# A change to a kernel

A Trainium2 kernel in raw Bass. Each change is traced through the code before it is run; then its result is given, and at the end why.

## The inputs

From the reference program:

~~~python
D_MODEL = 1024
BATCH = 1
SEQ = 256
DEPTH = 1
GRID_W = 64
NA_HEADS = 8
NA_HEAD_DIM = 64
NA_ROWS = 8
NA_COLS = 16
SWA_Q_HEADS = 8
SWA_KV_HEADS = 2
SWA_HEAD_DIM = 64
SWA_WINDOW = 128
SWA_BLOCK = 128
ROPE_THETA = 10000.0
N_EXPERTS = 32
TOP_K = 4
D_FF_EXPERT = 1024
SWIGLU_LIMIT = 7.0
SWIGLU_ALPHA = 1.702
EXPERT_BLOCK = 256
RMS_EPS = 1e-5
NA_WIDTH = NA_HEADS * NA_HEAD_DIM
SWA_Q_WIDTH = SWA_Q_HEADS * SWA_HEAD_DIM
SWA_KV_WIDTH = SWA_KV_HEADS * SWA_HEAD_DIM
IN_SIZES = (NA_WIDTH, NA_WIDTH, NA_WIDTH, SWA_Q_WIDTH, SWA_KV_WIDTH, SWA_KV_WIDTH, D_MODEL, D_MODEL)
D_IN = sum(IN_SIZES)
IN_SPLITS = tuple(int(v) for v in np.cumsum(IN_SIZES)[:-1])
kernel_name = 'hybrid_natten_swa_moe_encoder'
_drawn_inputs = setup_inputs
def setup_inputs(seed: int = 0) -> dict:
    key = jax.random.key(seed)
    ks = jax.random.split(key, 18)
    f32 = jnp.float32
    def nrm(k, shape, scale):
        return jax.random.normal(k, shape, f32) * scale
    return {
        'x': nrm(ks[0], (BATCH, SEQ, D_MODEL), 1.0),
        'norm1_g': 1.0 + nrm(ks[1], (DEPTH, D_MODEL), 0.02),
        'w_in': nrm(ks[2], (DEPTH, D_MODEL, D_IN), D_MODEL ** -0.5),
        'b_in': nrm(ks[3], (DEPTH, D_IN), 0.02),
        'na_rpb': nrm(ks[4], (DEPTH, NA_HEADS, 2 * NA_ROWS - 1, 2 * NA_COLS - 1), 0.5),
        'swa_sinks': nrm(ks[5], (DEPTH, SWA_Q_HEADS), 1.0),
        'w_up_a': nrm(ks[6], (DEPTH, NA_WIDTH, D_MODEL), NA_WIDTH ** -0.5),
        'w_up_b': nrm(ks[7], (DEPTH, SWA_Q_WIDTH, D_MODEL), SWA_Q_WIDTH ** -0.5),
        'w_out': nrm(ks[8], (DEPTH, D_MODEL, D_MODEL), D_MODEL ** -0.5),
        'norm2_g': 1.0 + nrm(ks[9], (DEPTH, D_MODEL), 0.02),
        'w_router': nrm(ks[10], (DEPTH, D_MODEL, N_EXPERTS), D_MODEL ** -0.5),
        'b_router': nrm(ks[11], (DEPTH, N_EXPERTS), 0.01),
        'w1': nrm(ks[12], (DEPTH, N_EXPERTS, D_MODEL, 2 * D_FF_EXPERT), D_MODEL ** -0.5),
        'b1': nrm(ks[13], (DEPTH, N_EXPERTS, 2 * D_FF_EXPERT), 0.02),
        'w2': nrm(ks[14], (DEPTH, N_EXPERTS, D_FF_EXPERT, D_MODEL), D_FF_EXPERT ** -0.5),
        'b2': nrm(ks[15], (DEPTH, N_EXPERTS, D_MODEL), 0.02),
        'final_g': 1.0 + nrm(ks[16], (D_MODEL,), 0.02),
    }
def setup_inputs(seed=0):
    import zlib
    import numpy as np
    out = dict(_drawn_inputs(seed))
    spreads = {}
    factors = {'swa_sinks': 64.0,
     'b1': 14.988,
     'b2': 17.365,
     'final_g': 23.39,
     'norm1_g': 3.84,
     'norm2_g': 4.646,
     'b_router': 5.13}
    for name, (base, spread) in spreads.items():
        noise = np.random.default_rng([zlib.crc32(name.encode()), seed]).standard_normal(out[name].shape)
        drawn = base * np.exp(spread * noise) if base else spread * noise
        out[name] = __import__('jax').numpy.asarray(drawn.astype(out[name].dtype))
    for name, factor in factors.items():
        out[name] = (out[name] * factor).astype(out[name].dtype)
    return out
~~~

## The kernel

This version passes the check below. Parts that the changes do not touch are left out, as marked.

~~~python
from contextlib import ExitStack
import numpy as np
import concourse.bass as bass
from concourse import mybir
F32 = mybir.dt.float32
BF16 = mybir.dt.bfloat16
I32 = mybir.dt.int32
ALU = mybir.AluOpType
ACT = mybir.ActivationFunctionType
AX = mybir.AxisListType
P = 128
D = 1024
T = 256
MT = T // P
KD = D // P
GRID_W, ROWS, NA_ROWS, NA_COLS = 64, 4, 8, 16
HEADS, DH = 8, 64
NA_W = HEADS * DH
KV_HEADS = 2
WINDOW = 128
THETA = 10000.0
E, TOPK, FF = 32, 4, 1024
LIMIT, ALPHA, EPS = 7.0, 1.702, 1e-5
D_IN = 3 * NA_W + NA_W + 2 * KV_HEADS * DH + 2 * D
SCALE = DH ** -0.5
CW = 256
SLOT_F = 2048
SLOTS = 12
N_IN = D_IN // CW
N_UP = 4
N_OUT = D // CW
PRE = N_IN + N_UP + N_OUT
W1_CH, W2_CH = D // P, FF // (2 * P)
HELD = 9
HELD_EARLY = 5
CAP = 64
OVER = 16
OVER_MAX = T * TOPK // (CAP + 1)
NBC = E + OVER
DR = 6
RPB_W = 2 * NA_COLS - 1
RPB = (2 * NA_ROWS - 1) * RPB_W
NEG = -1.0e30
FAR = 4096.0
_W_KEPT = [("ident", P), ("before", P), ("slot", P), ("over", OVER), ("expert", 1)]
_W_ATTN = [("rot", P), ("dup", 2 * P), ("dup_rot", 2 * P), ("cos", T), ("sin", T), ("na_mask", GRID_W),
           ("swa_mask", MT * T)]
KEPT_W, ATTN_W = (sum(w for _, w in part) for part in (_W_KEPT, _W_ATTN))
CONST = {}
# ... lines 50 to 53 left out
CONST_W = _at
# ... lines 55 to 76 left out
    first = np.clip(col - NA_COLS // 2, 0, GRID_W - NA_COLS)[:, None]
# ... lines 78 to 89 left out
    def __init__(self, eng, sem):
        self.eng, self.sem, self.base, self.n = eng, sem, 0, 0
    def link(self, ins):
        ins.then_inc(self.sem, 1)
        self.n += 1
        self.eng.wait_ge(self.sem, self.base + self.n)
def build_block(nc, consts, x_in, norm1_g, w_in, b_in, na_rpb, swa_sinks, w_up_a, w_up_b, w_out,
                norm2_g, w_router, b_router, w1, b1, w2, b2, final_g, out):
    with ExitStack() as ctx:
        def sb(name, shape, dt=F32):
            return ctx.enter_context(nc.sbuf_tensor(name, shape, dt))
        def sem(name):
            return ctx.enter_context(nc.semaphore(name))
# ... lines 103 to 105 left out
        h2 = hT[:].rearrange("p k t -> p (k t)").rearrange("p (m d) -> p m d", m=MT)
# ... lines 107 to 109 left out
        def attn_buf(n):
            left[0] += n
            return arena[:, left[0] - n:left[0]]
        def late_buf(n):
            right[0] -= n
            return arena[:, right[0]:right[0] + n]
# ... lines 116 to 122 left out
        cut = lambda a, n: work[:, a:a + n]
# ... lines 124 to 145 left out
        b2_sb = tables[0:E, 2 * FF:2 * FF + D]
# ... lines 147 to 152 left out
        g2_b = sb("g2_b", [P, D])
# ... lines 154 to 156 left out
        ones = sb("ones", [P, P])
# ... lines 158 to 162 left out
        rstd = sb("rstd", [P, 3, MT])
# ... lines 164 to 177 left out
        place = sb("place", [P, MT, NBC])
        share = sb("share", [P, MT, NBC])
        is_exp = sb("is_exp", [E, NBC])
        shareT, placeT = rtmp[0:E, 0, :], rtmp[0:E, 1, :]
        extra = sb("extra", [E, 4])
        from_j = sb("from_j", [E, OVER])
        sel_off = sb("sel_off", [E, OVER])
        ctrl = sb("ctrl", [1, OVER + 1], I32)
        b1_pick = sb("b1_pick", [E, CAP])
        bank = ctx.enter_context(nc.psum_tensor("bank", [P, 8, 512], F32))
# ... lines 188 to 195 left out
        route_landed, expert_bias_landed = sem("route_landed"), sem("expert_bias_landed")
# ... lines 197 to 199 left out
        pool_step = sem("pool_step")
        ones_set, ssq_act = sem("ones_set"), sem("ssq_act")
        msq_ready, rstd_ready, h_ready = sem("msq_ready"), sem("rstd_ready"), sem("h_ready")
# ... lines 203 to 210 left out
        h2_ready, x2T_done, x2T_ready = sem("h2_ready"), sem("x2T_done"), sem("x2T_ready")
        logT_done, logT_ready, log_done = sem("logT_done"), sem("logT_ready"), sem("log_done")
        top_ready, top_exp, chosen_ready, count_done = sem("top_ready"), sem("top_exp"), sem("chosen_ready"), sem("count_done")
        place_ready, extra_ready, start_done = sem("place_ready"), sem("extra_ready"), sem("start_done")
        tr_done, tr_ready, list_done, ctrl_ready = sem("tr_done"), sem("tr_ready"), sem("list_done"), sem("ctrl_ready")
        pick_ready, pick_g_ready, b1_pick_ready = sem("pick_ready"), sem("pick_g_ready"), sem("b1_pick_ready")
        xg_done, xg_ready, xgT_done, xgT_ready = sem("xg_done"), sem("xg_ready"), sem("xgT_done"), sem("xgT_ready")
        gate_ready, sigm_ready, hid_ready = sem("gate_ready"), sem("sigm_ready"), sem("hid_ready")
        hidT_done, hidT_ready = sem("hidT_done"), sem("hidT_ready")
        scatT_done, scatT_ready, down_ready, scatter_done = sem("scatT_done"), sem("scatT_ready"), sem("down_ready"), sem("scatter_done")
        sum_started = sem("sum_started")
        y_done, out_ready, out_stored = sem("y_done"), sem("out_ready"), sem("out_stored")
        def C(name):
            at = CONST[name]
            if at.start < KEPT_W:
                return cst[:, at]
            return attn_cst[:, at.start - KEPT_W:at.stop - KEPT_W]
        def slot_of(chunk):
            return chunk % SLOTS
        def landings(chunk):
            return 16 * (chunk // SLOTS + 1)
        def expert_slot(c):
            return slot_of(PRE + c), landings(PRE + c)
        BLK = W1_CH + W2_CH
        assert BLK == SLOTS and N_IN * CW == D_IN
        UNITS = HEADS
        GATE_C = 9
        ROPE_C = GATE_C
        UNIT_C = [4, 6, 7, 8, 11, 12, 13, 14]
        TURN_C = [6, 7, 8, 9, 12, 13, 14, 15]
        unit_at = lambda table, c: table.index(c) if c in table else None
        LAST_PLAIN = TURN_C[-1]
        BS, BT, BO, BK = 3, 5, 7, 2
        BG, BU, BX, BH = 4, 5, 6, 7
        def from_right(v):
            v = v.rearrange("p (r c) -> p r c", c=GRID_W)
            return bass.AP(v.tensor, v.offset + GRID_W - 1, [list(d) for d in v.ap[:2]] + [[-1, GRID_W]])
        def bcast(v, at, n):
            return bass.AP(v.tensor, at, [[0, P], [1, n]])
        block = ctx.enter_context(nc.Block())
        @block.sync
        def _(sp):
# ... lines 253 to 259 left out
            def chunk_source(n):
                if n < N_IN:
                    return w_in[0, :, n * CW:(n + 1) * CW].rearrange("(k p) n -> p k n", p=P)
                n -= N_IN
                if n < N_UP:
                    w = (w_up_a, w_up_b)[n % 2]
                    return w[0, :, n // 2 * 512:(n // 2 + 1) * 512].rearrange("(k p) n -> p k n", p=P)
                n -= N_UP
                return w_out[0, :, n * CW:(n + 1) * CW].rearrange("(k p) n -> p k n", p=P)
            for n in range(PRE):
# ... lines 270 to 287 left out
                if n == 8:
                    sp.dma_start(g2_b[:], bcast(norm2_g, 0, D)).then_inc(route_landed, 16)
                    sp.dma_start(wr[:], w_router[0].rearrange("(k p) e -> p k e", p=P)).then_inc(route_landed, 16)
                    sp.dma_start(br_b[:], bcast(b_router, 0, E)).then_inc(route_landed, 16)
                if n == PRE - 2:
                    sp.wait_ge(scores_done, UNITS)
                    sp.dma_start(b1_sb, b1[0]).then_inc(expert_bias_landed, 16)
                    sp.dma_start(b2_sb, b2[0]).then_inc(expert_bias_landed, 16)
            def chunk_of_w2(e, c, dst):
                r0 = (c - W1_CH) * 2 * P
                src = w2[0, bass.ds(e, 1), r0:r0 + 2 * P, :].rearrange("e (j p) n -> p (e j) n", p=P)
                return sp.dma_start(dst.rearrange("p (j n) -> p j n", j=2), src)
            def load_held(first, last):
                for n in range(first, last):
                    chunk_of_w2(E - HELD + n, BLK - 1, held[:, n, :]).then_inc(held_landed, 16)
            def load_expert(e, blk, has_held=False):
                one = bass.ds(e, 1)
                for c in range(BLK - 1 if has_held else BLK):
                    sp.wait_ge(chunk_used, blk * BLK + PRE + c - SLOTS + 1)
                    s = expert_slot(c)[0]
                    if c < W1_CH:
                        src = w1[0, one, c * P:(c + 1) * P, :].rearrange("e p n -> p (e n)")
                        sp.dma_start(ring[:, s, :], src).then_inc(landed[s], 16)
                    else:
                        chunk_of_w2(e, c, ring[:, s, :]).then_inc(landed[s], 16)
# ... lines 313 to 316 left out
            load_held(HELD_EARLY, HELD - 1)
            sp.wait_ge(h2_ready, MT)
            sp.wait_ge(sum_started, 1)
            load_held(HELD - 1, HELD)
# ... lines 321 to 323 left out
            with sp.Fori(E - HELD, E) as blk:
                load_expert(blk, blk, has_held=True)
            sp.wait_ge(ctrl_ready, 1)
            n_over = sp.value_load(ctrl[0:1, OVER:OVER + 1], min_val=0, max_val=OVER_MAX)
            with sp.If(n_over > 0):
# ... lines 329 to 334 left out
            for m in range(MT):
                sp.wait_ge(out_ready, m + 1)
                sp.dma_start(out[0, m * P:(m + 1) * P, :], h2[:, m, :]).then_inc(out_stored, 16)
            sp.wait_ge(out_stored, 16 * MT)
        @block.gpsimd
        def _(pool):
            pool.memset(ones[:], 1.0).then_inc(ones_set, 1)
            pool.memset(zeros[:], 0.0).then_inc(ones_set, 1)
            pool.memset(minus_half[:], -0.5).then_inc(pool_step, 1)
            pool.wait_ge(pool_step, 1)
            def power(n, tiles, count):
                pool.wait_ge(msq_ready, count)
                pool.tensor_tensor(rstd[:, n, tiles], msq[:, n, tiles], minus_half[:, tiles], ALU.pow).then_inc(rstd_ready, 1)
            power(0, slice(0, 1), 1)
            power(0, slice(1, 2), 2)
            pool.wait_ge(bias_landed, 16 * 2 * HEADS)
            pool.wait_ge(consts_landed, 16)
            for hd in range(HEADS):
                v = na_bias[:, hd, :].rearrange("p (a c) -> p a c", c=GRID_W)
                mask = C("na_mask").rearrange("p (o c) -> p o c", o=1).to_broadcast([P, DR, GRID_W])
                pool.tensor_tensor(v, v, mask, ALU.add).then_inc(masked_bias, 1)
            power(1, slice(0, MT), 3)
            power(2, slice(0, 1), 4)
            power(2, slice(1, 2), 5)
        @block.tensor
        def _(pe):
            pe.wait_ge(ident_landed, 16)
            pe.wait_ge(vec_landed, 48)
            pe.transpose(bank[:, 4, 0:n_vec], vec_rows[0:n_vec, :], C("ident")[0:n_vec, 0:n_vec]).then_inc(vec_done, 1)
            for m in range(MT):
                pe.wait_ge(h_ready, m + 1)
# ... lines 366 to 412 left out
            def turn_probs(u):
                pe.wait_ge(prob_ready, u + 1)
                if u:
                    pe.wait_ge(probT_ready, u)
                if u == 4:
                    pe.wait_ge(rope_ready, 1)
                for i in range(2):
                    for kt in range(2):
                        for qt in range(MT):
                            last = pe.transpose(bank[:, BT + i, kt * T + qt * P:kt * T + (qt + 1) * P],
                                                prob[u % 2][:, i, qt, kt * P:(kt + 1) * P], C("ident"))
                last.then_inc(probT_done, 1)
# ... lines 425 to 437 left out
            def rotate():
                pe.wait_ge(consts_landed, 16)
                pe.wait_ge(proj_read_dve, GATE_C)
                pe.wait_ge(o_ready, 4)
                for b in range(4):
                    pe.matmul(half_(BT + b // 2)[:, b % 2, :], C("rot"), qbT[:, b, :], start=True, stop=True)
                for g in range(KV_HEADS):
                    pe.matmul(half_(BO)[:, g, :], C("dup")[:, g * P:(g + 1) * P], kraw[:], start=True, stop=True)
                    last = pe.matmul(half_(BK)[:, g, :], C("dup_rot")[:, g * P:(g + 1) * P], kraw[:],
                                     start=True, stop=True)
                last.then_inc(rope_done, 1)
# ... lines 449 to 470 left out
            LOG = 7
            def router(n):
                pe.wait_ge(x2_ready, n + 1)
                dst = half_(4 + n % 2)
                if n >= 2:
                    pe.wait_ge(x2T_ready, n - 1)
                for j in range(2):
                    for m in range(MT):
                        last = pe.transpose(dst[:, j, m * P:(m + 1) * P], x[:, m, n * CW + j * P:n * CW + (j + 1) * P],
                                            C("ident"))
                last.then_inc(x2T_done, 1)
            def router_product(n):
                pe.wait_ge(x2T_ready, n + 1)
                for k in range(2 * n, 2 * n + 2):
                    last = pe.matmul(bank[0:E, LOG, 0:T], wr[:, k, :], x2T[:, k, :], start=k == 0, stop=k == KD - 1)
                if n == N_OUT - 1:
                    last.then_inc(logT_done, 1)
            pe.wait_ge(route_landed, 48)
            for n in range(N_OUT):
                c = N_IN + N_UP + n
# ... lines 491 to 506 left out
            def start_sum(m):
                for a in range(2):
                    last = pe.matmul(bank[:, 2 * m + a, :], C("ident"), x[:, m, a * 512:(a + 1) * 512],
                                     start=True, stop=False, skip_group_check=True)
                return last
# ... lines 512 to 526 left out
            start_sum(1).then_inc(sum_started, 1)
            def gather():
                for m in range(MT):
                    for a in range(2):
                        last = pe.matmul(bank[CAP * a:CAP * (a + 1), BX, :], pick[:, m, :],
                                         h2[:, m, a * 512:(a + 1) * 512], start=m == 0, stop=m == 1)
                last.then_inc(xg_done, 1)
            def turn(dst, src, n, done):
                for j in range(n):
                    last = pe.transpose(quarter(dst)[:, j, :], src(j), C("ident"))
                last.then_inc(done, 1)
            turn_gathered = lambda: turn(BX, lambda j: xg[:, j * P:(j + 1) * P], 4, xgT_done)
            pe.wait_ge(pick_ready, 1)
            pe.wait_ge(h2_ready, MT)
            gather()
            pe.wait_ge(xg_ready, 1)
            turn_gathered()
            def add_b2():
                for m in range(MT):
                    for a in range(2):
                        pe.matmul(bank[:, 2 * m + a, :], shareT[:, m * P:(m + 1) * P], b2_sb[:, a * 512:(a + 1) * 512],
                                  start=False, stop=False, skip_group_check=True)
            def list_blocks():
                pe.wait_ge(extra_ready, 1)
                pe.wait_ge(xgT_ready, 2)
                pe.wait_ge(down_ready, 1)
                pe.matmul(bank[0:E, BX, 0:1], C("before")[0:E, 0:E], extra[:, 0:1], start=True, stop=True).then_inc(start_done, 1)
                pe.wait_ge(tr_ready, 1)
                for m in range(MT):
                    pe.transpose(bank[0:E, BH, m * P:(m + 1) * P], share[:, m, 0:E], C("ident"))
                    last = pe.transpose(bank[0:E, BH, (2 + m) * P:(3 + m) * P], place[:, m, 0:E], C("ident"))
                last.then_inc(tr_done, 1)
                pe.wait_ge(tr_ready, 2)
                over = is_exp[:, E:NBC]
                for m in range(MT):
                    tok = slice(m * P, (m + 1) * P)
                    pe.matmul(bank[:, BX, m * OVER:(m + 1) * OVER], placeT[:, tok], over, start=True, stop=False)
                    pe.matmul(bank[:, BX, m * OVER:(m + 1) * OVER], ones[0:E, :], sel_off[:], start=False, stop=True)
                    pe.matmul(bank[:, BX, (2 + m) * OVER:(3 + m) * OVER], shareT[:, tok], over, start=True, stop=True)
                pe.matmul(bank[0:1, BX, 4 * OVER:5 * OVER], C("expert")[0:E, :], over, start=True, stop=True)
                pe.matmul(bank[0:1, BX, 5 * OVER:5 * OVER + 1], extra[:, 0:1], ones[0:E, 0:1],
                          start=True, stop=True).then_inc(list_done, 1)
                add_b2()
                pe.wait_ge(ctrl_ready, 1)
            def scatter():
                for m in range(MT):
                    for a in range(2):
                        rows = slice(CAP * a, CAP * (a + 1))
                        last = pe.matmul(bank[:, 2 * m + a, :], scatT[rows, m * P:(m + 1) * P], down_s[rows, :],
                                         start=False, stop=False, skip_group_check=True)
                last.then_inc(scatter_done, 1)
            def expert_block(b, first=False):
                pe.wait_ge(b1_pick_ready, b + 1)
                pe.wait_ge(scatT_ready, b + 1)
                parts = [(BG, 0), (BG, 1), (BU, 0), (BU, 1)]
                for q, (bk, a) in enumerate(parts):
                    pe.matmul(bank[CAP * a:CAP * (a + 1), bk, :], b1_pick[:], b1_sb[:, q * 512:(q + 1) * 512],
                              start=True, stop=False)
                if not first:
                    pe.wait_ge(down_ready, b)
                    pe.wait_ge(scatT_ready, b + 1)
                    scatter()
                pe.wait_ge(xgT_ready, b + 1)
                for k in range(W1_CH):
                    s, count = expert_slot(k)
                    pe.wait_ge(landed[s], b * 16 + count)
                    kT = xgT[:, (k % 4) * P + k // 4 * CAP:(k % 4) * P + (k // 4 + 1) * CAP]
                    for q, (bk, a) in enumerate(parts):
                        last = pe.matmul(bank[CAP * a:CAP * (a + 1), bk, :], kT, ring[:, s, q * 512:(q + 1) * 512],
                                         start=False, stop=k == W1_CH - 1)
                    last.then_inc(chunk_used, 1)
                pe.wait_ge(pick_ready, b + 2)
                gather()
                pe.wait_ge(hid_ready, b + 1)
                turn(BH, lambda j: hid[:, j * P:(j + 1) * P], 4, hidT_done)
                pe.wait_ge(pick_g_ready, b + 1)
                turn(BU, lambda m: pick_g[:, m, :], MT, scatT_done)
                pe.wait_ge(xg_ready, b + 2)
                turn_gathered()
                pe.wait_ge(hidT_ready, b + 1)
                for f in range(2 * W2_CH):
                    s, count = expert_slot(W1_CH + f // 2)
                    if f % 2 == 0:
                        pe.wait_ge(landed[s], b * 16 + count)
                    fT = hidT[:, (f % 4) * P + f // 4 * CAP:(f % 4) * P + (f // 4 + 1) * CAP]
                    for a in range(2):
                        last = pe.matmul(bank[CAP * a:CAP * (a + 1), BH, :], fT,
                                         ring[:, s, f % 2 * D + a * 512:f % 2 * D + (a + 1) * 512],
                                         start=f == 0, stop=f == 2 * W2_CH - 1)
                    if f % 2:
                        last.then_inc(chunk_used, 1)
                if first:
                    list_blocks()
            pe.sem_inc(scatT_done, 1)
            pe.sem_inc(scatter_done, 1)
            pe.wait_ge(expert_bias_landed, 32)
            expert_block(0, first=True)
            with pe.Fori(1, E) as b:
                expert_block(b)
            n_over = pe.value_load(ctrl[0:1, OVER:OVER + 1], min_val=0, max_val=OVER_MAX)
            with pe.If(n_over > 0):
                with pe.Fori(0, OVER_MAX) as j:
                    with pe.If(j < n_over):
                        expert_block(j + E)
                    pe.nop()
                pe.nop()
            pe.wait_ge(down_ready, n_over + E)
            pe.wait_ge(scatT_ready, n_over + (E + 1))
            scatter()
            for m in range(MT):
# ... lines 637 to 641 left out
        def _(dve):
            ch = Chain(dve, dve_step)
            def norm1():
                dve.wait_ge(x_landed[0], 16)
                ch.link(dve.tensor_tensor_reduce(out=h[:, 0, :], in0=x[:, 0, :], in1=x[:, 0, :], scale=1.0, scalar=0.0,
                                                 op0=ALU.mult, op1=ALU.add, accum_out=ssq[:, 0, 0:1]))
                for m in range(MT):
                    if m == 1:
                        dve.wait_ge(ssq_act, 1)
                    dve.tensor_scalar(msq[:, 0, m:m + 1], ssq[:, 0, m:m + 1], 1.0 / D, EPS,
                                      ALU.mult, ALU.add).then_inc(msq_ready, 1)
                    dve.wait_ge(rstd_ready, m + 1)
                    dve.tensor_scalar(h[:, m, :], x[:, m, :], rstd[:, 0, m:m + 1], None, ALU.mult).then_inc(h_ready, 1)
            dve.wait_ge(ones_set, 2)
            norm1()
# ... lines 657 to 689 left out
            def rotary():
                two = lambda n: C(n).rearrange("p (o t) -> p o t", o=1).to_broadcast([P, 2, T])
                dve.wait_ge(rope_done, 1)
                for b in range(2):
                    q = qbT[:, 2 * b:2 * b + 2, :]
                    dve.tensor_tensor(rtmp[:], half_(BT + b), two("sin"), ALU.mult)
                    ch.link(dve.tensor_tensor(q, q, two("cos"), ALU.mult))
                    ch.link(dve.tensor_tensor(q, q, rtmp[:], ALU.add))
                dve.tensor_tensor(rtmp[:], half_(BO), two("cos"), ALU.mult)
                ch.link(dve.tensor_tensor(rtmp2[:], half_(BK), two("sin"), ALU.mult))
                dve.tensor_tensor(kbT, rtmp[:], rtmp2[:], ALU.add).then_inc(rope_ready, 1)
# ... lines 701 to 723 left out
            def softmax_back(u):
                s = prob[u % 2]
                dve.wait_ge(exp_ready, u + 1)
                if u >= 4:
                    ch.link(dve.tensor_tensor(den[:], den[:], e_sink[:], ALU.add))
                ch.link(dve.reciprocal(den[:], den[:]))
                for i in range(2):
                    inv = den[:, i, :].rearrange("p (m o) -> p m o", o=1).to_broadcast([P, MT, T])
                    last = dve.tensor_tensor(s[:, i, :, :], s[:, i, :, :], inv, ALU.mult)
                last.then_inc(prob_ready, 1)
            def read_output(u):
                dve.wait_ge(o_done, u + 1)
                dst, src = oT[:, u, :], bank[:, BO, 0:T]
                if u < 4:
                    dst, src = dst.rearrange("p (r c) -> p r c", c=GRID_W), from_right(src)
                dve.tensor_copy(dst, src).then_inc(o_ready, 1)
# ... lines 740 to 766 left out
                dve.tensor_tensor(xs, xs, half_(n), ALU.add).then_inc(x2_ready, 1)
            dve.wait_ge(x2_ready, N_OUT)
            dve.wait_ge(ssq_act, 2)
            ch.link(dve.tensor_reduce(ssq[:, 1, :], ssq_part[:].rearrange("p n m -> p m n"), AX.X, ALU.add))
            dve.tensor_scalar(msq[:, 1, :], ssq[:, 1, :], 1.0 / D, EPS, ALU.mult, ALU.add).then_inc(msq_ready, 1)
            dve.wait_ge(route_landed, 48)
            dve.wait_ge(logT_done, 1)
            dve.tensor_copy(logT, bank[0:E, 7, 0:T]).then_inc(logT_ready, 1)
            dve.wait_ge(rstd_ready, 3)
            dve.wait_ge(log_done, 1)
            for m in range(MT):
                last = dve.scalar_tensor_tensor(out=logit[:, m, :], in0=bank[:, 6, m * E:(m + 1) * E],
                                                scalar=rstd[:, 1, m:m + 1], in1=br_b[:], op0=ALU.mult, op1=ALU.add)
            ch.link(last)
            for m in range(MT):
# ... lines 782 to 790 left out
                                              ALU.mult, ALU.add)
            ch.link(last)
            ch.link(dve.scalar_tensor_tensor(out=equal[:], in0=nth[:], scalar=float(TOPK), in1=equal[:],
                                             op0=ALU.is_le, op1=ALU.mult))
            dve.tensor_tensor(chosen[:], above[:], equal[:], ALU.add).then_inc(chosen_ready, 1)
            dve.memset(place[:, :, E:NBC], -1.0)
            for m in range(MT):
                dve.scalar_tensor_tensor(out=h2[:, m, :], in0=x[:, m, :], scalar=rstd[:, 1, m:m + 1], in1=g2_b[:],
                                         op0=ALU.mult, op1=ALU.mult).then_inc(h2_ready, 1)
            dve.wait_ge(chosen_ready, 1)
            dve.wait_ge(rank_done, 1)
            rank = bank[:, 5, 0:MT * E].rearrange("p (m e) -> p m e", m=MT)
            ch.link(dve.scalar_tensor_tensor(out=place[:, :, 0:E], in0=rank, scalar=FAR, in1=chosen[:],
                                             op0=ALU.add, op1=ALU.mult))
            dve.tensor_scalar(place[:, :, 0:E], place[:, :, 0:E], -FAR, None, ALU.add).then_inc(place_ready, 1)
            dve.wait_ge(place_ready, 1)
            dve.wait_ge(kept_consts_landed, 16)
            def make_pick(col):
                for m in range(MT):
                    last = dve.tensor_scalar(pick[:, m, :], C("slot")[:, 0:CAP], place[:, m, col], None, ALU.is_equal)
                last.then_inc(pick_ready, 1)
            def make_b1_pick(col):
                dve.tensor_copy(b1_pick[:], is_exp[:, col].to_broadcast([E, CAP])).then_inc(b1_pick_ready, 1)
            make_pick(bass.ds(0, 1))
            ch.link(dve.tensor_copy(is_exp[:, 0:E], C("ident")[0:E, 0:E]))
# ... lines 816 to 821 left out
            ch.link(dve.tensor_tensor(share[:, :, 0:E], share[:, :, 0:E], inv, ALU.mult))
            def count_blocks():
                dve.wait_ge(count_done, 1)
                count = bank[0:E, BH, 0:1]
                dve.tensor_scalar(extra[:, 1:2], count, float(CAP), None, ALU.is_gt)
                ch.link(dve.tensor_scalar(extra[:, 2:3], count, float(2 * CAP), None, ALU.is_gt))
                dve.tensor_scalar(extra[:, 3:4], count, float(3 * CAP), None, ALU.is_gt)
                ch.link(dve.tensor_tensor(extra[:, 1:2], extra[:, 1:2], extra[:, 2:3], ALU.add))
                dve.tensor_tensor(extra[:, 0:1], extra[:, 1:2], extra[:, 3:4], ALU.add).then_inc(extra_ready, 1)
            def list_blocks():
                dve.wait_ge(start_done, 1)
                over = is_exp[:, E:NBC]
                ch.link(dve.tensor_copy(extra[:, 1:2], bank[0:E, BX, 0:1]))
                ch.link(dve.tensor_scalar(from_j[:], C("over")[0:E, :], extra[:, 1:2], None, ALU.subtract))
                dve.tensor_scalar(sel_off[:], from_j[:], 0.0, None, ALU.is_ge)
                ch.link(dve.tensor_scalar(over, from_j[:], extra[:, 0:1], None, ALU.is_lt))
                ch.link(dve.tensor_tensor(over, over, sel_off[:], ALU.mult))
                ch.link(dve.tensor_scalar(from_j[:], from_j[:], 1.0, -float(CAP), ALU.add, ALU.mult))
                dve.tensor_tensor(sel_off[:], from_j[:], over, ALU.mult).then_inc(tr_ready, 1)
                dve.wait_ge(tr_done, 1)
                dve.tensor_copy(shareT, bank[0:E, BH, 0:T])
                dve.tensor_copy(placeT, bank[0:E, BH, T:2 * T]).then_inc(tr_ready, 1)
                dve.wait_ge(list_done, 1)
                lists = bank[:, BX, 0:4 * OVER].rearrange("p (a m j) -> p a m j", a=2, m=MT)
                dve.tensor_copy(place[:, :, E:NBC], lists[:, 0])
                dve.tensor_copy(share[:, :, E:NBC], lists[:, 1])
                dve.tensor_copy(ctrl[:], bank[0:1, BX, 4 * OVER:5 * OVER + 1]).then_inc(ctrl_ready, 1)
                dve.wait_ge(ctrl_ready, 1)
            chain = [ch.n]
            STEPS = 2
            def expert_block(b, first=False):
                one, nxt = bass.ds(b, 1), bass.ds(b + 1, 1)
                if first:
                    count_blocks()
                    chain[0] = ch.n
                    ch.base, ch.n = ch.n, 0
                else:
                    ch.base, ch.n = b * STEPS + chain[0], 0
                dve.wait_ge(scatT_done, b + 1)
                for m in range(MT):
                    last = dve.tensor_scalar(pick_g[:, m, :], C("slot"), place[:, m, one], share[:, m, one],
                                             ALU.is_equal, ALU.mult)
                last.then_inc(pick_g_ready, 1)
                dve.wait_ge(xg_done, b + 1)
                make_pick(nxt)
                dve.wait_ge(chunk_used, b * BLK + PRE + W1_CH)
                dve.tensor_scalar(gate_s, bank[:, BG, :], LIMIT, None, ALU.min).then_inc(gate_ready, 1)
                ch.link(dve.tensor_scalar(up_s, bank[:, BU, :], LIMIT, -LIMIT, ALU.min, ALU.max))
                dve.wait_ge(gate_ready, b + 1)
                ch.link(dve.scalar_tensor_tensor(out=up_s, in0=up_s, scalar=1.0, in1=gate_s, op0=ALU.add, op1=ALU.mult))
                dve.wait_ge(sigm_ready, b + 1)
                dve.tensor_tensor(hid, up_s, sig_s, ALU.mult).then_inc(hid_ready, 1)
                make_b1_pick(nxt)
                dve.wait_ge(hidT_done, b + 1)
                dve.tensor_copy(hidT, bank[:, BH, :]).then_inc(hidT_ready, 1)
                dve.wait_ge(chunk_used, b * BLK + PRE + BLK)
                dve.wait_ge(scatter_done, b + 1)
                dve.tensor_copy(down_s, bank[:, BH, :]).then_inc(down_ready, 1)
                assert ch.n == STEPS
                if first:
                    list_blocks()
                    chain[0] += ch.n - STEPS
            expert_block(0, first=True)
            with dve.Fori(1, E) as b:
                expert_block(b)
            n_over = dve.value_load(ctrl[0:1, OVER:OVER + 1], min_val=0, max_val=OVER_MAX)
            with dve.If(n_over > 0):
                with dve.Fori(0, OVER_MAX) as j:
# ... lines 890 to 894 left out
            for m in range(MT):
                dve.wait_ge(ssq_act, 3 + m)
                dve.tensor_scalar(msq[:, 2, m:m + 1], ssq[:, 2, m:m + 1], 1.0 / D, EPS,
                                  ALU.mult, ALU.add).then_inc(msq_ready, 1)
                dve.wait_ge(rstd_ready, 4 + m)
                dve.scalar_tensor_tensor(out=h2[:, m, :], in0=bank[:, 2 * m:2 * m + 2, :].rearrange("p b n -> p (b n)"),
                                         scalar=rstd[:, 2, m:m + 1], in1=gf_b[:], op0=ALU.mult, op1=ALU.mult).then_inc(out_ready, 1)
        @block.scalar
        def _(act):
# ... lines 904 to 906 left out
            def exponentials(u):
                s = prob[u % 2]
                act.wait_ge(max_ready, u + 1)
                if u >= 4:
                    act.activation(e_sink[:], e_sink[:], ACT.Exp)
                for i in range(2):
                    for qt in range(MT):
                        last = act.activation(s[:, i, qt, :], s[:, i, qt, :], ACT.Exp,
                                              bias=neg_mx[:, i, qt:qt + 1], accum_out=den[:, i, qt:qt + 1])
                last.then_inc(exp_ready, 1)
            def read_probs(u):
                act.wait_ge(probT_done, u + 1)
                if u:
                    act.wait_ge(o_done, u)
                act.activation(probT[:].rearrange("p i k t -> p (i k t)"),
                               bank[:, BT:BT + 2, :].rearrange("p b n -> p (b n)"), ACT.Identity).then_inc(probT_ready, 1)
            def read_gates(c):
                act.wait_ge(chunk_used, c + 1)
                for a in range(2):
                    b = 2 * (c - GATE_C) + a
                    last = act.activation(gates[:, b, :], half_(c % 3)[:, a, :],
                                          ACT.Identity if c < LAST_PLAIN else ACT.Sigmoid, bias=vec[:, 2 * c + a:2 * c + a + 1])
                last.then_inc(proj_read_act, 1)
# ... lines 930 to 959 left out
            def copy_gathered(b):
                act.wait_ge(xg_done, b + 1)
                act.activation(xg, bank[:, BX, :], ACT.Identity).then_inc(xg_ready, 1)
            def copy_gatheredT(b):
                act.wait_ge(xgT_done, b + 1)
                act.activation(xgT, bank[:, BX, :], ACT.Identity).then_inc(xgT_ready, 1)
            copy_gathered(0)
            copy_gatheredT(0)
            def place_held(i):
                s = expert_slot(BLK - 1)[0]
                act.wait_ge(chunk_used, (i + (E - HELD)) * BLK + PRE)
                act.activation(ring[:, s, :], held[:, bass.ds(i, 1), :].rearrange("p s n -> p (s n)"),
                               ACT.Identity).then_inc(landed[s], 16)
            def expert_block(b):
                act.wait_ge(gate_ready, b + 1)
                act.activation(sig_s, gate_s, ACT.Sigmoid, scale=ALPHA).then_inc(sigm_ready, 1)
                copy_gathered(b + 1)
                act.wait_ge(scatT_done, b + 2)
                act.wait_ge(scatter_done, b + 1)
                act.activation(scatT, bank[:, BU, 0:T], ACT.Identity).then_inc(scatT_ready, 1)
                copy_gatheredT(b + 1)
            act.sem_inc(scatT_ready, 1)
            expert_block(0)
            with act.Fori(1, E - HELD) as b:
                expert_block(b)
            act.wait_ge(held_landed, 16 * HELD)
            with act.Fori(0, HELD) as i:
                place_held(i)
                expert_block(i + (E - HELD))
            act.wait_ge(ctrl_ready, 1)
            n_over = act.value_load(ctrl[0:1, OVER:OVER + 1], min_val=0, max_val=OVER_MAX)
            with act.If(n_over > 0):
# ... lines 992 to 1000 left out
_INS = ["x", "norm1_g", "w_in", "b_in", "na_rpb", "swa_sinks", "w_up_a", "w_up_b", "w_out", "norm2_g",
        "w_router", "b_router", "w1", "b1", "w2", "b2", "final_g"]
def kernel(**inputs):
    import concourse.bacc as bacc
    from concourse.bass_utils import run_bass_kernel_spmd
    nc = bacc.Bacc("TRN2", target_bir_lowering=False, num_devices=1, dynamic_dma_scratch_size=1024)
    arrays, args = {}, []
    for name, a in [("consts", shape_constants())] + [(n, np.ascontiguousarray(inputs[n])) for n in _INS]:
        arrays[f"in_{name}"] = a
        args.append(nc.dram_tensor(f"in_{name}", a.shape, mybir.dt.from_np(a.dtype), kind="ExternalInput").ap())
    out = nc.dram_tensor("out_0", (1, T, D), F32, kind="ExternalOutput").ap()
    build_block(nc, *args, out)
    r = run_bass_kernel_spmd(nc, [arrays], core_ids=[0])
    return r.results[0]["out_0"]
~~~

## The check

Each version is built for the chip and then run in the instruction-level simulator with its race detector on. The run must end, and the outputs must be finite and agree with the reference within bounds. A version can fail by a data race, a semaphore race, a deadlock, NaN or inf, wrong values, a read of memory that it has not written, or a refusal by the build. The simulator fills memory that was never written with NaN and refuses most reads of bytes that still belong to an earlier tile.

## Change 1, to the kernel above

~~~diff
--- before.py
+++ after.py
@@ -536,38 +536,33 @@
                     last = pe.transpose(quarter(dst)[:, j, :], src(j), C("ident"))
                 last.then_inc(done, 1)
             turn_gathered = lambda: turn(BX, lambda j: xg[:, j * P:(j + 1) * P], 4, xgT_done)
-            pe.wait_ge(pick_ready, 1)
-            pe.wait_ge(h2_ready, MT)
-            gather()
-            pe.wait_ge(xg_ready, 1)
-            turn_gathered()
             def add_b2():
                 for m in range(MT):
                     for a in range(2):
                         pe.matmul(bank[:, 2 * m + a, :], shareT[:, m * P:(m + 1) * P], b2_sb[:, a * 512:(a + 1) * 512],
                                   start=False, stop=False, skip_group_check=True)
-            def list_blocks():
-                pe.wait_ge(extra_ready, 1)
-                pe.wait_ge(xgT_ready, 2)
-                pe.wait_ge(down_ready, 1)
-                pe.matmul(bank[0:E, BX, 0:1], C("before")[0:E, 0:E], extra[:, 0:1], start=True, stop=True).then_inc(start_done, 1)
-                pe.wait_ge(tr_ready, 1)
-                for m in range(MT):
-                    pe.transpose(bank[0:E, BH, m * P:(m + 1) * P], share[:, m, 0:E], C("ident"))
-                    last = pe.transpose(bank[0:E, BH, (2 + m) * P:(3 + m) * P], place[:, m, 0:E], C("ident"))
-                last.then_inc(tr_done, 1)
-                pe.wait_ge(tr_ready, 2)
-                over = is_exp[:, E:NBC]
-                for m in range(MT):
-                    tok = slice(m * P, (m + 1) * P)
-                    pe.matmul(bank[:, BX, m * OVER:(m + 1) * OVER], placeT[:, tok], over, start=True, stop=False)
-                    pe.matmul(bank[:, BX, m * OVER:(m + 1) * OVER], ones[0:E, :], sel_off[:], start=False, stop=True)
-                    pe.matmul(bank[:, BX, (2 + m) * OVER:(3 + m) * OVER], shareT[:, tok], over, start=True, stop=True)
-                pe.matmul(bank[0:1, BX, 4 * OVER:5 * OVER], C("expert")[0:E, :], over, start=True, stop=True)
-                pe.matmul(bank[0:1, BX, 5 * OVER:5 * OVER + 1], extra[:, 0:1], ones[0:E, 0:1],
-                          start=True, stop=True).then_inc(list_done, 1)
-                add_b2()
-                pe.wait_ge(ctrl_ready, 1)
+            def list_blocks(step):
+                if step == 0:
+                    pe.wait_ge(extra_ready, 1)
+                    pe.matmul(bank[0:E, BH, 0:1], C("before")[0:E, 0:E], extra[:, 0:1],
+                              start=True, stop=True).then_inc(start_done, 1)
+                if step == 1:
+                    pe.wait_ge(tr_ready, 1)
+                    for m in range(MT):
+                        pe.transpose(bank[0:E, BH, m * P:(m + 1) * P], share[:, m, 0:E], C("ident"))
+                        last = pe.transpose(bank[0:E, BH, (2 + m) * P:(3 + m) * P], place[:, m, 0:E], C("ident"))
+                    last.then_inc(tr_done, 1)
+                if step == 2:
+                    pe.wait_ge(tr_ready, 2)
+                    over = is_exp[:, E:NBC]
+                    for m in range(MT):
+                        tok = slice(m * P, (m + 1) * P)
+                        pe.matmul(bank[:, BH, m * OVER:(m + 1) * OVER], placeT[:, tok], over, start=True, stop=False)
+                        pe.matmul(bank[:, BH, m * OVER:(m + 1) * OVER], ones[0:E, :], sel_off[:], start=False, stop=True)
+                        pe.matmul(bank[:, BH, (2 + m) * OVER:(3 + m) * OVER], shareT[:, tok], over, start=True, stop=True)
+                    pe.matmul(bank[0:1, BH, 4 * OVER:5 * OVER], C("expert")[0:E, :], over, start=True, stop=True)
+                    pe.matmul(bank[0:1, BH, 5 * OVER:5 * OVER + 1], extra[:, 0:1], ones[0:E, 0:1],
+                              start=True, stop=True).then_inc(list_done, 1)
             def scatter():
                 for m in range(MT):
                     for a in range(2):
@@ -575,14 +570,17 @@
                         last = pe.matmul(bank[:, 2 * m + a, :], scatT[rows, m * P:(m + 1) * P], down_s[rows, :],
                                          start=False, stop=False, skip_group_check=True)
                 last.then_inc(scatter_done, 1)
-            def expert_block(b, first=False):
+            parts = [(BG, 0), (BG, 1), (BU, 0), (BU, 1)]
+            LIST_K = [0, 2, 4]
+            def add_b1(b):
                 pe.wait_ge(b1_pick_ready, b + 1)
                 pe.wait_ge(scatT_ready, b + 1)
-                parts = [(BG, 0), (BG, 1), (BU, 0), (BU, 1)]
                 for q, (bk, a) in enumerate(parts):
                     pe.matmul(bank[CAP * a:CAP * (a + 1), bk, :], b1_pick[:], b1_sb[:, q * 512:(q + 1) * 512],
                               start=True, stop=False)
+            def expert_block(b, first=False):
                 if not first:
+                    add_b1(b)
                     pe.wait_ge(down_ready, b)
                     pe.wait_ge(scatT_ready, b + 1)
                     scatter()
@@ -595,6 +593,8 @@
                         last = pe.matmul(bank[CAP * a:CAP * (a + 1), bk, :], kT, ring[:, s, q * 512:(q + 1) * 512],
                                          start=False, stop=k == W1_CH - 1)
                     last.then_inc(chunk_used, 1)
+                    if first and k in LIST_K:
+                        list_blocks(LIST_K.index(k))
                 pe.wait_ge(pick_ready, b + 2)
                 gather()
                 pe.wait_ge(hid_ready, b + 1)
@@ -616,10 +616,21 @@
                     if f % 2:
                         last.then_inc(chunk_used, 1)
                 if first:
-                    list_blocks()
+                    add_b2()
+            def add_b2():
+                for m in range(MT):
+                    for a in range(2):
+                        pe.matmul(bank[:, 2 * m + a, :], shareT[:, m * P:(m + 1) * P], b2_sb[:, a * 512:(a + 1) * 512],
+                                  start=False, stop=False, skip_group_check=True)
             pe.sem_inc(scatT_done, 1)
             pe.sem_inc(scatter_done, 1)
+            pe.wait_ge(pick_ready, 1)
+            pe.wait_ge(h2_ready, MT)
+            gather()
             pe.wait_ge(expert_bias_landed, 32)
+            add_b1(0)
+            pe.wait_ge(xg_ready, 1)
+            turn_gathered()
             expert_block(0, first=True)
             with pe.Fori(1, E) as b:
                 expert_block(b)
@@ -831,7 +842,7 @@
             def list_blocks():
                 dve.wait_ge(start_done, 1)
                 over = is_exp[:, E:NBC]
-                ch.link(dve.tensor_copy(extra[:, 1:2], bank[0:E, BX, 0:1]))
+                ch.link(dve.tensor_copy(extra[:, 1:2], bank[0:E, BH, 0:1]))
                 ch.link(dve.tensor_scalar(from_j[:], C("over")[0:E, :], extra[:, 1:2], None, ALU.subtract))
                 dve.tensor_scalar(sel_off[:], from_j[:], 0.0, None, ALU.is_ge)
                 ch.link(dve.tensor_scalar(over, from_j[:], extra[:, 0:1], None, ALU.is_lt))
@@ -842,21 +853,15 @@
                 dve.tensor_copy(shareT, bank[0:E, BH, 0:T])
                 dve.tensor_copy(placeT, bank[0:E, BH, T:2 * T]).then_inc(tr_ready, 1)
                 dve.wait_ge(list_done, 1)
-                lists = bank[:, BX, 0:4 * OVER].rearrange("p (a m j) -> p a m j", a=2, m=MT)
+                lists = bank[:, BH, 0:4 * OVER].rearrange("p (a m j) -> p a m j", a=2, m=MT)
                 dve.tensor_copy(place[:, :, E:NBC], lists[:, 0])
                 dve.tensor_copy(share[:, :, E:NBC], lists[:, 1])
-                dve.tensor_copy(ctrl[:], bank[0:1, BX, 4 * OVER:5 * OVER + 1]).then_inc(ctrl_ready, 1)
+                dve.tensor_copy(ctrl[:], bank[0:1, BH, 4 * OVER:5 * OVER + 1]).then_inc(ctrl_ready, 1)
                 dve.wait_ge(ctrl_ready, 1)
             chain = [ch.n]
             STEPS = 2
             def expert_block(b, first=False):
                 one, nxt = bass.ds(b, 1), bass.ds(b + 1, 1)
-                if first:
-                    count_blocks()
-                    chain[0] = ch.n
-                    ch.base, ch.n = ch.n, 0
-                else:
-                    ch.base, ch.n = b * STEPS + chain[0], 0
                 dve.wait_ge(scatT_done, b + 1)
                 for m in range(MT):
                     last = dve.tensor_scalar(pick_g[:, m, :], C("slot"), place[:, m, one], share[:, m, one],
@@ -864,6 +869,11 @@
                 last.then_inc(pick_g_ready, 1)
                 dve.wait_ge(xg_done, b + 1)
                 make_pick(nxt)
+                if first:
+                    count_blocks()
+                    list_blocks()
+                    chain[0] = ch.n
+                ch.base, ch.n = b * STEPS + chain[0], 0
                 dve.wait_ge(chunk_used, b * BLK + PRE + W1_CH)
                 dve.tensor_scalar(gate_s, bank[:, BG, :], LIMIT, None, ALU.min).then_inc(gate_ready, 1)
                 ch.link(dve.tensor_scalar(up_s, bank[:, BU, :], LIMIT, -LIMIT, ALU.min, ALU.max))
@@ -878,9 +888,6 @@
                 dve.wait_ge(scatter_done, b + 1)
                 dve.tensor_copy(down_s, bank[:, BH, :]).then_inc(down_ready, 1)
                 assert ch.n == STEPS
-                if first:
-                    list_blocks()
-                    chain[0] += ch.n - STEPS
             expert_block(0, first=True)
             with dve.Fori(1, E) as b:
                 expert_block(b)
~~~

### Trace

1. The diff, in its order.
 - Tensor engine: the initial `gather()`, the `xg_ready` wait and `turn_gathered()` leave their old place. Bank BX = 6; semaphores pick_ready, h2_ready, xg_ready, xgT_done.
 - Tensor engine: `list_blocks` takes a step number and moves from bank BX to bank BH = 7. Its waits on `xgT_ready` 2, `down_ready` 1 and `ctrl_ready` 1 go.
 - Tensor engine: `add_b1(b)` is split out of `expert_block`. Banks BG = 4 and BU = 5; waits on b1_pick_ready and scatT_ready.
 - Tensor engine: the three list steps run after k = 0, 2, 4 of the first block; `add_b2()` runs at its end and is redefined with the same body.
 - Tensor engine: the start order becomes two `sem_inc`, `gather()`, bias wait, `add_b1(0)`, `xg_ready` wait, `turn_gathered()`, `expert_block(0)`.
 - Vector engine: list reads come from BH; `count_blocks` and `list_blocks` move to after `make_pick(nxt)` of block 0; the chain base is set there.

2. Names. `parts` is assigned before any call of `add_b1`. `add_b2` is called inside `expert_block`, which runs after the redefinition. `LIST_K.index(k)` gives 0, 1, 2 for k = 0, 2, 4. All names are bound when used.

3. Vector chain count. In block 0, `count_blocks` and `list_blocks` run with base 0 and a growing `ch.n`; then `chain[0] = ch.n` and `ch.base, ch.n = 0 * 2 + chain[0], 0`. The links up to `assert ch.n == STEPS` are the `up_s` clamp and the `scalar_tensor_tensor`, two in all. For b = 1 the base is 2 + chain[0], which is the true total. The count holds.

4. Bank BH in the first block. Does step 0 overwrite the count before the Vector engine has read it? Step 0 waits `extra_ready` 1, which the last instruction of `count_blocks` raises, after the `ch.link` that follows all three reads of `count`. Step 1 follows `tr_ready` 1, after the linked copy of `bank[0:E, BH, 0:1]`. Step 2 follows `tr_ready` 2, raised by the `placeT` copy, which stands behind the `shareT` copy on the Vector queue; the Trainium skill's PSUM page calls that queue strict FIFO. The hidden transposes into BH follow `hid_ready` 1, which the Vector engine raises after `dve.wait_ge(ctrl_ready, 1)`. BH is handed over in turn.

5. The accumulation groups in step 2: each pair in `m * OVER` columns opens with `start=True` and is closed by its own second matmul before another group opens, so no open partial sum loses its bits.

6. The removed waits. `xgT_ready` 2 and `down_ready` 1 protected BX and BH in the old place; the lists no longer use BX, and BH has not yet been used by the down projection. `ctrl_ready` 1 on the Tensor engine served `pe.value_load(ctrl...)`; that load now comes after `pe.wait_ge(hid_ready, b + 1)`, and the Vector engine issues the `hid` product after its own `ctrl_ready` wait. That removal is covered.

7. Vector side of block 0. It waits `scatT_done` 1 (first `pe.sem_inc`), then `xg_done` 1 (initial gather), raises `pick_ready` to 2, then waits `count_done`, whose producer is in unprinted lines, and `start_done`. The Tensor engine reaches step 0 after k = 0 without needing anything from the Vector engine beyond `extra_ready`. No cycle exists between these two engines here, provided the Tensor engine reaches block 0.

8. Does the Tensor engine reach block 0? Its new start, by hand:
 - `pe.sem_inc(scatT_done, 1)`, `pe.sem_inc(scatter_done, 1)`.
 - `pe.wait_ge(pick_ready, 1)` and `pe.wait_ge(h2_ready, MT)`: the Vector engine raises these before block 0.
 - `gather()` raises `xg_done` to 1.
 - `pe.wait_ge(expert_bias_landed, 32)`: two DMAs of 16 on the sync queue after `scores_done`.
 - `add_b1(0)`: `pe.wait_ge(b1_pick_ready, 1)`, then `pe.wait_ge(scatT_ready, 1)`.
 - Only afterwards `pe.wait_ge(xg_ready, 1)` and `turn_gathered()`, whose last transpose raises `xgT_done` to 1.

9. Who raises `scatT_ready` to 1? The Scalar engine's stream reads `copy_gathered(0)`, `copy_gatheredT(0)`, then, after function definitions, `act.sem_inc(scatT_ready, 1)`, then `expert_block(0)`.
 - `copy_gathered(0)` waits `xg_done` 1: met by the gather; it raises `xg_ready` to 1.
 - `copy_gatheredT(0)` opens with `act.wait_ge(xgT_done, 1)`. The only increment of `xgT_done` is inside `turn_gathered()`, which the Tensor engine has not issued.
 - `act.sem_inc(scatT_ready, 1)` lies behind that wait.
 The Tensor engine therefore holds at `scatT_ready` ≥ 1 with the value 0, and the Scalar engine holds at `xgT_done` ≥ 1 with the value 0.

10. Could another increment fill `scatT_ready`? The other printed one is on the `scatT` copy in the Scalar `expert_block`, later in the same stream and itself waiting `scatT_done` 2. Could an unprinted Scalar line before it supply one? The final wait `scatT_ready ≥ n_over + (E + 1)` is 33 with no overflow: 1 from the `sem_inc` plus 32 copies. An extra early one would break that pairing, so none is expected.

11. Could the `sem_inc` slip past the wait? The skill's PSUM page says a sequencer instruction waits only for earlier engine instructions to be dispatched. If the wait were folded into the copy and the copy queued unstarted, the increment might run ahead. But `act.wait_ge(xgT_done, b + 1)` is written as its own instruction in the stream, and it precedes the increment. Relying on fusion would be relying on unseen builder behaviour; the printed order blocks.

12. The old order, for contrast: `turn_gathered()` was issued before `expert_block(0)` waited on `scatT_ready`, so the Scalar engine passed `copy_gatheredT(0)` and raised it. Hoisting `add_b1(0)`, with its inherited `scatT_ready` wait, above `turn_gathered()` reverses that.

13. Remaining place: `add_b1(0)` writes banks 4 and 5. Bank 5 holds the rank, read before `place_ready`; `b1_pick_ready` 1 comes from an unprinted line whose position is not decisive here, since the matmuls are never issued.

14. Weighing. The list move is ordered. The cycle Tensor (`scatT_ready`) → Scalar (`xgT_done`) → Tensor (`turn_gathered`) does not depend on timing or data, and it comes before any output is written. The Vector engine then stalls at `start_done`, and the sync engine at `chunk_used`. The forecast is a deadlock.

Verdict before the run: it deadlocks (chance of passing: 5 in 100).

### Result

The version deadlocked.

~~~text
DeadlockException: Deadlock detected!
simulate(): machine quiescent with 44 timeline(s) still parked — deadlock:
  core 0 I-1266: parked on SemWait { wait: SyncWait { sync_type: semaphore, id: 183, ant_name: Some("scatT_ready"), wait_mode: sem_ge_imm, wait_value: Some(1), wait_reg: None }, receive_overhead_ns: 29 }
  core 0 I-1922: parked on SemWait { wait: SyncWait { sync_type: semaphore, id: 165, ant_name: Some("start_done"), wait_mode: sem_ge_imm, wait_value: Some(1), wait_reg: None }, receive_overhead_ns: 7 }
[cut]
~~~

## Trying a fix

Step 9 found this: the first parked wait, `scatT_ready` ≥ 1, is the Tensor engine's in `add_b1(0)`; the second, `start_done` ≥ 1, is the Vector engine's, downstream. The message is then cut. The initial credit must precede `copy_gatheredT(0)`; moving it there keeps the hoisted bias product.

~~~diff
--- before.py
+++ after.py
@@ -971,4 +971,5 @@
                 act.wait_ge(xgT_done, b + 1)
                 act.activation(xgT, bank[:, BX, :], ACT.Identity).then_inc(xgT_ready, 1)
+            act.sem_inc(scatT_ready, 1)
             copy_gathered(0)
             copy_gatheredT(0)
@@ -986,5 +987,4 @@
                 act.activation(scatT, bank[:, BU, 0:T], ACT.Identity).then_inc(scatT_ready, 1)
                 copy_gatheredT(b + 1)
-            act.sem_inc(scatT_ready, 1)
             expert_block(0)
             with act.Fori(1, E - HELD) as b:
~~~

The Scalar engine now gives its credit before either gathered copy, so `add_b1(0)` runs, then `turn_gathered()` raises `xgT_done`. The total of `scatT_ready` is unchanged. Bank 5's rank was read before `pick_ready`, and router reads of banks 4 and 5 precede `x2T_ready`. The remaining risk is an unprinted reader of those banks, or a fault in the moved list steps, which the deadlock cut off; the traced handovers of BH make that unlikely. Chance of passing: 88 in 100.

The patched version passed the check.

The run confirms that the early credit ends the deadlock and that the moved list steps pass; the patched version was not run on a chip. The patch cures the fault and gives up no part of the change. "The initial credit must precede `copy_gatheredT(0)`" holds only while `add_b1(0)` stays ahead of `turn_gathered()`; swapping those two also mends it, at the cost of that hoist. That router reads precede `x2T_ready` was guessed from left-out lines.

## Why change 1 failed

The deciding rule comes from the code: a wait can end only if its increment does not lie behind it. Before the change `turn_gathered()` came ahead of the first `scatT_ready` wait, so the scalar stream could reach its credit. That credit stands for no copy into `scatT`, so it may be given early. A chip would hang too if the scalar engine's written wait holds back the increment after it, as in the simulator (not run).

The trace in hindsight. The forecast was right. Step 9 decided it, by listing the scalar stream in order. Recounted, steps 3 and 10 hold: the vector chain has 2 links after the new base, matching `STEPS`, and `scatT_ready` reaches 1 + 32 = 33 without overflow. The patched version's pass bears out the list handovers of step 4, which the deadlock had cut off. Step 10 rested partly on unprinted scalar lines and step 11 on no wait being folded into the copy; the park on `scatT_ready` settles both for the simulator. Step 7's `count_done` and step 13's first `b1_pick_ready` producers are left out; the vector park at `start_done` shows that `count_done` was met. Step 14's sync stall is not among the two parks printed.

To carry over. When work is hoisted on one engine together with its waits, check for each wait where the other engine's increment stands, even a bare `sem_inc` credit. If it lies behind a wait on something the first engine now issues only after the hoisted wait, and no other increment can meet that wait, the two deadlock.
